# A change to a kernel

A Trainium2 kernel in Tile for eight cores. Each change is traced through the code before it is run; then its result is given, and at the end why.

## The inputs

From the reference program:

~~~python
D_MODEL = 1024
BATCH = 1
SEQ = 512
DEPTH = 1
D_MIX = D_MODEL
D_ATTN = D_MIX // 2
N_ATTN_HEADS = 8
HEAD_DIM = D_ATTN // N_ATTN_HEADS
D_CONV = D_MIX - D_ATTN
CONV_WIDTH = 31
Q_BLOCK = 128
D_IN_PROJ = 3 * D_ATTN + N_ATTN_HEADS + 2 * D_CONV
N_KEYS = 128
N_EXPERTS = N_KEYS * N_KEYS
PEER_HEADS = 8
PEER_QUERY_DIM = 256
PEER_HALF = PEER_QUERY_DIM // 2
PEER_TOPK = 16
PEER_CHUNK = 128
D_PLE = 256
EPS = 1e-6
LN_EPS = 1e-5
kernel_name = "hymba_fox_conformer_peer_layer"
_drawn_inputs = setup_float32
def setup_float32(seed: int = 0) -> dict:
    key = jax.random.key(0)
    ks = jax.random.split(key, 24)
    f32 = jnp.float32
    nrm = lambda k, shape, sc: jax.random.normal(k, shape, f32) * sc
    gain = lambda k, shape: 1.0 + 0.05 * jax.random.normal(k, shape, f32)
    L = DEPTH
    return {
        "x": nrm(ks[0], (BATCH, SEQ, D_MODEL), 1.0),
        "p": nrm(ks[1], (DEPTH, BATCH, SEQ, D_PLE), 1.0),
        "ln_mix": gain(ks[2], (L, D_MODEL)),
        "w_in": nrm(ks[3], (L, D_MODEL, D_IN_PROJ), D_MODEL ** -0.5),
        "b_fgate": 2.0 + 0.5 * jax.random.normal(ks[4], (L, N_ATTN_HEADS), f32),
        "q_norm": gain(ks[5], (L, HEAD_DIM)),
        "k_norm": gain(ks[6], (L, HEAD_DIM)),
        "conv_w": nrm(ks[7], (L, CONV_WIDTH, 1, D_CONV), CONV_WIDTH ** -0.5),
        "conv_b": nrm(ks[8], (L, D_CONV), 0.02),
        "conv_ln_g": gain(ks[9], (L, D_CONV)),
        "conv_ln_b": nrm(ks[10], (L, D_CONV), 0.02),
        "attn_out_norm": gain(ks[11], (L, D_ATTN)),
        "conv_out_norm": gain(ks[12], (L, D_CONV)),
        "w_out": nrm(ks[13], (L, D_MIX, D_MODEL), D_MIX ** -0.5),
        "ln_ffn": gain(ks[14], (L, D_MODEL)),
        "w_peer_q": nrm(ks[15], (L, D_MODEL, PEER_HEADS * PEER_QUERY_DIM), D_MODEL ** -0.5),
        "sub_keys1": nrm(ks[16], (L, N_KEYS, PEER_HALF), PEER_HALF ** -0.5),
        "sub_keys2": nrm(ks[17], (L, N_KEYS, PEER_HALF), PEER_HALF ** -0.5),
        "expert_u": nrm(ks[18], (L, N_EXPERTS, D_MODEL), D_MODEL ** -0.5),
        "expert_v": nrm(ks[19], (L, N_EXPERTS, D_MODEL), PEER_HEADS ** -0.5),
        "ln_pl": gain(ks[20], (L, D_MODEL)),
        "w_pl_gate": nrm(ks[21], (L, D_MODEL, D_MODEL), D_MODEL ** -0.5),
        "w_pl_proj": nrm(ks[22], (L, D_PLE, D_MODEL), D_PLE ** -0.5),
    }
def setup_float32(seed=0):
    import zlib
    import numpy as np
    out = dict(_drawn_inputs(seed))
    spreads = {}
    factors = {'conv_ln_b': 3.472, 'ln_pl': 8.0}
    for name, (base, spread) in spreads.items():
        noise = np.random.default_rng([zlib.crc32(name.encode()), seed]).standard_normal(out[name].shape)
        drawn = base * np.exp(spread * noise) if base else spread * noise
        out[name] = __import__('jax').numpy.asarray(drawn.astype(out[name].dtype))
    for name, factor in factors.items():
        out[name] = (out[name] * factor).astype(out[name].dtype)
    return out
def setup_inputs():
    return {k: jnp.asarray(v).astype(jnp.bfloat16) for k, v in setup_float32(0).items()}
~~~

## The kernel

This version passes the check below. Parts that the changes do not touch are left out, as marked.

~~~python
import numpy as np
import ml_dtypes
import concourse.bass as bass
import concourse.tile as tile
from concourse import mybir
F32 = mybir.dt.float32
BF = mybir.dt.bfloat16
I32 = mybir.dt.int32
AF = mybir.ActivationFunctionType
OP = mybir.AluOpType
AX = mybir.AxisListType
PSUM = bass.MemoryType.PSUM
GROUPS = [list(range(8))]
ALL = ("core_a", "core_b", "hbm")
def input_shard_spec():
    return {
        "b_fgate": (None, ALL),
# ... lines 18 to 20 left out
        "expert_v": (None, ALL, None),
    }
def bc(ap, axis, n):
    u = ap.unsqueeze(axis)
    shape = list(u.shape)
    shape[axis] = n
# ... lines 27 to 33 stand in the diff
    out = outs[0]
    ET = mybir.EngineType
    order = tc.manual_schedule(engines={ET.PE, ET.DVE, ET.Activation, ET.SP})
    order.__enter__()
    S.preload_act_table_set("natural_log_exp_and_others")
    pid = G.partition_id()
    def after(inst, dep):
        tc.add_manual_dep(inst.ins, dep.ins.name,
                          mybir.DependencyInfo(mybir.DependencyClass.Sync, mybir.DependencyReason.DATA), reason="order")
        return inst
    def behind(inst, dep):
        tc.add_manual_dep(inst.ins, dep.ins.name,
                          mybir.DependencyInfo(mybir.DependencyClass.NoSync, mybir.DependencyReason.DATA), reason="order")
# ... lines 47 to 52 stand in the diff
    def t_(shape, dt, name, a=None, b=None):
        a, b = LIFE.get(name, (0, 5)) if a is None else (a, b)
        size = int(np.prod(shape[1:])) * (4 if dt in (F32, I32) else 2)
        size = -(-size // 64) * 64
        off = 0
        for lo, hi in sorted((lo, hi) for lo, hi, pa_, pb_ in placed if pa_ <= b and a <= pb_):
            if off + size <= lo:
                break
            off = max(off, hi)
        placed.append((off, off + size, a, b))
        return sb.tile(list(shape), dt, name=name, offset=off)
    def PA(shape=(128, 512), dt=F32):
        return pa.tile(list(shape), dt, name="pa_t", tag="pa")
    def PB(shape=(128, 512), dt=F32):
        return pb.tile(list(shape), dt, name="pb_t", tag="pb")
# ... lines 68 to 85 left out
    code = np.zeros(NC_, np.int32)
    for a0, na, nb, off in SEGS:
# ... lines 88 to 93 left out
    ci_d = nc.inline_tensor(np.ascontiguousarray(ci), name="cst_i")
    x = ins["x"][0]
    xT = t_((128, 8, 512), BF, "xT")
    def colraw(name, src, n, eng):
        tb = t_((128, n), BF, name + "_b")
        with nc.allow_non_contiguous_dma(reason="gain column"):
            eng.dma_start(tb[:], src.rearrange("(c p) -> p c", p=128))
        return tb
# ... lines 102 to 105 left out
    gmix_b = colraw("gmix", ins["ln_mix"][0], 8, D)
    D.dma_start_transpose(xT[:, :, 0:256], x[0:256, :])
    S.dma_start_transpose(xT[:, :, 256:512], x[256:512, :])
    win = t_((128, 8, 324), BF, "win")
    w_in = ins["w_in"][0].rearrange("(c p) n -> p c n", p=128)
    with nc.allow_non_contiguous_dma(reason="one gate column"):
        G.dma_start(win[:, :, 320:321], w_in[:, :, bass.ds(pid + 1536, 1)])
    for n, base in enumerate([0, 512, 1024, 1544, 2056]):
        G.dma_start(win[:, :, n * 64:(n + 1) * 64], w_in[:, :, bass.ds(pid * 64 + base, 64)])
    cb = t_(cbf.shape, BF, "cb")
    D.dma_start(cb[:], cb_d[:, :])
    ident = cb[:, 0:128]
    neg = cb[:, 128:256]
    selj_t = cb[:, 256:512].rearrange("p (j m) -> p j m", j=4)
# ... lines 120 to 136 stand in the diff
    with nc.allow_non_contiguous_dma(reason="conv bias"):
        cbias_b = t_((64, 1), BF, "cbias_b")
        G.dma_start(cbias_b[:], ins["conv_b"].rearrange("a c -> c a"))
# ... lines 140 to 167 stand in the diff
    G.iota(iotam[:], [[1, 128], [0, 16]], base=0, channel_multiplier=0, allow_small_or_imprecise_dtypes=True)
    wq = t_((128, 8, 2048), BF, "wq")
    wq_d = ins["w_peer_q"][0].rearrange("(c p) n -> p c n", p=128)
    def warm(n):
        wps = PB((128, 512))
        for _ in range(n):
            T.matmul(wps[:], wsc[:, 0:128], wsc[:], start=True, stop=True)
    wsc = t_((128, 512), BF, "wsc")
    V.memset(wsc[:], 0.0)
    warm(20)
    eps6 = t_((128, 1), F32, "eps6")
    V.memset(eps6[:], 1e-6)
    mhalf = t_((128, 1), F32, "mhalf")
    V.memset(mhalf[:], -0.5)
    one = t_((128, 1), F32, "one")
    V.memset(one[:], 1.0)
    uT = t_((128, 544), BF, "uT")
    V.memset(uT[:], 0.0)
    qkn = t_((128, 4, 2, 72), BF, "qkn")
    V.memset(qkn[:, :, 0, 64:67], 1.0)
    lf = t_((128, 2, 4), F32, "lf")
    V.memset(lf[:, 1, :], 0.0)
    gmix = colf("gmix", gmix_b, 8)
    xg = t_((128, 8, 512), BF, "xg")
    xsq = t_((128, 8, 512), BF, "xsq")
    zf = t_((128, 4, 320), F32, "zf")
    sqk = t_((128, 4, 128), F32, "sqk")
    ssk = t_((128, 4, 2), F32, "ssk")
    rs_ps = PB((128, 2, 4))
    def x_half(hf):
        hs = slice(hf * 256, hf * 256 + 256)
# ... lines 199 to 205 stand in the diff
        for c in range(8):
            T.matmul(rs_ps[:, 0, i:i + 1], xsq[:, c, i * 128:(i + 1) * 128], ones_b[:, 0:1], start=(c == 0), stop=(c == 7))
    def z_mm(i):
        zp = PA((128, 320))
        for c in range(8):
            T.matmul(zp[:], xg[:, c, i * 128:(i + 1) * 128], win[:, c, 0:320], start=(c == 0), stop=(c == 7))
        return zp
    def z_out(i, zp):
        S.activation(sqk[:, i, :], zp[:, 0:128], AF.Square)
        S.activation(zf[:, i, :], zp[:], AF.Copy)
    def z_red(i):
        V.tensor_reduce(ssk[:, i, :], sqk[:, i, :].rearrange("p (a d) -> p a d", a=2), AX.X, OP.add)
    x_half(0)
# ... lines 219 to 232 stand in the diff
    sums(2)
    sums(3)
    z2 = z_mm(2)
    z3 = z_mm(3)
    warm(4)
# ... lines 238 to 243 stand in the diff
    r = t_((128, 4), F32, "r")
    S.activation(r[:], ms[:], AF.Ln)
    S.activation(r[:], r[:], AF.Exp, scale=-0.5)
    epq = t_((128, 4), F32, "epq")
    V.tensor_scalar(epq[:], ms[:], 64e-6, None, OP.mult)
    fl = t_((128, 4), F32, "fl")
    V.tensor_tensor(fl[:], rs_ps[:, 1, :], r[:], OP.mult)
    V.tensor_scalar(fl[:], fl[:], bff[:, 0:1], None, OP.add)
    fa = t_((128, 4), F32, "fa")
    V.scalar_tensor_tensor(fa[:], fl[:], -1.0, fl[:], OP.mult, OP.min)
    S.activation(fa[:], fa[:], AF.Exp)
    S.activation(fa[:], fa[:], AF.Ln, bias=one[:])
    z_out(2, z2)
# ... lines 257 to 262 stand in the diff
        V.tensor_tensor(lf[:, 1, i:i + 1], lf[:, 1, i - 1:i], lf[:, 0, i - 1:i], OP.add)
# ... lines 264 to 269 stand in the diff
    S.activation(ssk[:], ssk[:], AF.Ln, scale=1.0 / 64)
    S.activation(ssk[:], ssk[:], AF.Exp, scale=-0.5)
    V.tensor_tensor(ag[:, 2:4, :], zf[:, 2:4, 192:320], bc(r[:, 2:4], 2, 128), OP.mult)
    eg = t_((128, 4, 64), F32, "eg")
    V.tensor_scalar(eg[:], ag[:, :, 64:128], -1.0, 40.0, OP.mult, OP.min)
    S.activation(eg[:], eg[:], AF.Exp)
    S.activation(eg[:], eg[:], AF.Ln, bias=one[:])
    S.activation(eg[:], eg[:], AF.Exp, scale=-1.0)
    Fn = t_((128, 4), F32, "Fn")
    qt0 = t_((128, 4, 64), F32, "qt0")
    zqk = zf[:, :, 0:128].rearrange("p i (a d) -> p i a d", a=2)
    V.tensor_scalar(Fn[:], F_ps[:], -1.0, None, OP.mult)
    V.tensor_tensor(qt0[:], zqk[:, :, 0, :], bc(ssk[:, :, 0], 2, 64), OP.mult)
# ... lines 283 to 287 left out
    ud = t_((128, 4, 2, 64), BF, "ud")
# ... lines 289 to 292 left out
    qaT = t_((67, 512), BF, "qaT")
    kaT = t_((67, 512), BF, "kaT")
# ... lines 295 to 306 left out
    vn = t_((128, 4, 64), BF, "vn")
    ysa = t_((128, 4, 64), BF, "ysa")
    ysc = t_((128, 4, 64), BF, "ysc")
    pes = [t_((128, 512), BF, "pe%d" % i) for i in range(4)]
    pTs = [t_((128, 512), BF, "pT%d" % i) for i in range(4)]
    nm = t_((128, 4), F32, "nm")
    sm = t_((128, 4), F32, "sm")
    rc = t_((128, 4), F32, "rc")
    cps = PA((64, 512))
    def conv(m0, m1):
        for m in range(m0, m1):
            T.matmul(cps[:], dw[:, m, :], uT[:, 2 * m:2 * m + 512], start=(m == 0), stop=(m == 15))
    sps = {}
    def a_s(i):
        W = (i + 1) * 128
        sp = PA((128, 512))
        T.matmul(sp[:, 0:W], qaT[:, i * 128:(i + 1) * 128], kaT[:, 0:W], start=True, stop=False)
        T.matmul(sp[:, W - 128:W], ident, neg, start=False, stop=True)
        V.tensor_reduce(nm[:, i:i + 1], sp[:, 0:W], AX.X, OP.max, negate=True)
        S.activation(pes[i][:, 0:W], sp[:, 0:W], AF.Exp, bias=nm[:, i:i + 1], accum_out=sm[:, i:i + 1])
    def a_t(i):
        tp = PB((128, 512), BF)
        for kb in range(i + 1):
            T.transpose(tp[:, kb * 128:(kb + 1) * 128], pes[i][:, kb * 128:(kb + 1) * 128], ident)
        V.tensor_copy(pTs[i][:, 0:(i + 1) * 128], tp[:, 0:(i + 1) * 128])
    def a_v(i):
        op = PB((128, 64))
        for kb in range(i + 1):
            T.matmul(op[:], pTs[i][:, kb * 128:(kb + 1) * 128], vn[:, kb, :], start=(kb == 0), stop=(kb == i))
        sps[i] = op
# ... lines 337 to 365 stand in the diff
            (recv,) = cc.sems
            inc = cc.remote_dma_broadcast_einops(dst, src, remote_sem=recv, **kw)
            cc.wait_inc(recv, inc, acquire=[dst])
    yrc = t_((128, 4, 64), BF, "yrc")
    exch(yrc[:].rearrange("p i c -> p (i c)"), ysc[:].rearrange("p i c -> p (i c)"), "e1c", rearrange="R (S j) c -> S (R j) c")
    a_v(2)
    a_o(2)
    a_t(3)
    a_v(3)
    a_o(3)
    yra = t_((128, 4, 64), BF, "yra")
    exch(yra[:].rearrange("p i c -> p (i c)"), ysa[:].rearrange("p i c -> p (i c)"), "e1a", rearrange="R (S j) c -> S (R j) c")
# ... lines 378 to 391 stand in the diff
    stp = PB((128, 2, 4))
    T.matmul(stp[:].rearrange("p a i -> p (a i)"), selm, st[:].rearrange("p a i -> p (a i)"), start=True, stop=True)
    mo = t_((128, 2, 4), F32, "mo")
    V.tensor_scalar(mo[:], stp[:], 1.0 / 512, None, OP.mult)
    rv = t_((128, 4), F32, "rv")
    mu2 = t_((128, 4), F32, "mu2")
    V.tensor_tensor(mu2[:], mo[:, 1, :], mo[:, 1, :], OP.mult)
    V.tensor_tensor(mu2[:], mo[:, 0, :], mu2[:], OP.subtract)
    V.tensor_scalar(rv[:], mu2[:], 0.0, 1e-5, OP.max, OP.add)
    S.activation(rv[:], rv[:], AF.Ln)
    S.activation(rv[:], rv[:], AF.Exp, scale=-0.5)
    t0 = t_((128, 4, 64), F32, "t0")
    V.tensor_tensor(t0[:], yrc[:], bc(mo[:, 1, :], 2, 64), OP.subtract)
# ... lines 405 to 408 left out
    e0 = t_((128, 4, 64), F32, "e0")
# ... lines 410 to 413 left out
    s1 = t_((128, 4), F32, "s1")
# ... lines 415 to 418 left out
    ra = t_((128, 4), F32, "ra")
# ... lines 420 to 423 left out
    yn = t_((128, 4, 128), BF, "yn")
    ta = t_((128, 4, 64), F32, "ta")
    V.tensor_tensor(ta[:], yra[:], bc(ra[:], 2, 64), OP.mult)
    s2 = t_((128, 4), F32, "s2")
# ... lines 428 to 431 left out
    rcv = t_((128, 4), F32, "rcv")
    S.activation(rcv[:], sp2[:], AF.Ln, bias=eps6[:], scale=1.0 / 512)
    S.activation(rcv[:], rcv[:], AF.Exp, scale=-0.5)
    V.tensor_tensor(t0[:], t0[:], bc(gains[:, 1, :], 1, 4), OP.mult)
    V.tensor_tensor(yn[:, :, 0:64], ta[:], bc(gains[:, 0, :], 1, 4), OP.mult)
    V.tensor_tensor(yn[:, :, 64:128], t0[:], bc(rcv[:], 2, 64), OP.mult)
    yT = t_((128, 8, 4, 16), BF, "yT")
    tp = PB((128, 4, 128), BF)
    for i in range(4):
        T.transpose(tp[:, i, :], yn[:, i, :], ident)
    V.tensor_copy(yT[:].rearrange("p r i j -> p i r j"), tp[:].rearrange("p i (r j) -> p i r j", r=8))
    for n in range(8):
        for R in range(8):
            T.matmul(hp[:, n, :], wo[:, R, n * 128:(n + 1) * 128], yT[:, R, :, :].rearrange("p i j -> p (i j)"),
# ... lines 446 to 454 stand in the diff
    gffn = colf("gffn", gffn_b, 8)
    gpl = colf("gpl", gpl_b, 8)
    hg = t_((128, 8, 64), F32, "hg")
    V.tensor_tensor(hg[:], hp[:], bc(gffn[:], 2, 64), OP.mult)
    h_nat(0, 3)
    ssp = PB((128, 64))
    for n in range(8):
        T.matmul(ssp[:], ones_b, hsq[:, n, :], start=(n == 0), stop=(n == 7))
    h_nat(3, 8)
    rb = t_((128, 64), F32, "rb")
    S.activation(rb[:], ssp[:], AF.Ln, bias=eps6[:], scale=1.0 / 1024)
    S.activation(rb[:], rb[:], AF.Exp, scale=-0.5)
    S.preload_act_table_set("gelu_apprx_tanh_and_others")
    xn = t_((128, 8, 64), BF, "xn")
    V.tensor_tensor(xn[:], hg[:], bc(rb[:], 1, 8), OP.mult)
    V.tensor_copy(hT[:], hp[:])
# ... lines 471 to 477 stand in the diff
    for i in range(2, 4):
        D.dma_start_transpose(UT[:, :, i * 512:(i + 1) * 512], eu[i * 512:(i + 1) * 512, :])
    qT = t_((128, 2, 2, 8, 32), BF, "qT")
    for hh in range(2):
        qp = PB((128, 8, 64))
        for m in range(8):
            col = (hh * 8 + m) * 128
            for c in range(8):
                T.matmul(qp[:, m, :], wq[:, c, col:col + 128], xn[:, c, :], start=(c == 0), stop=(c == 7))
        for f in range(2):
            dstv = qT[:, f, :, hh * 4:(hh + 1) * 4, :].rearrange("p a h t -> p h a t")
# ... lines 489 to 493 left out
    vv = t_((128, 16, 1024), BF, "vv")
# ... lines 495 to 497 left out
    wp = t_((128, 2, 1024), BF, "wp")
    D.dma_start(wp[:], ins["w_pl_proj"][0].rearrange("(c p) n -> p c n", p=128))
    wg = t_((128, 8, 1024), BF, "wg")
    D.dma_start(wg[:], ins["w_pl_gate"][0].rearrange("(c p) n -> p c n", p=128))
    ha = t_((128, 16, 4, 8, 16), BF, "ha")
    def u_block(e):
        up = PA((128, 8, 64))
        for c in range(8):
            T.matmul(up[:], UT[:, c, e * 128:(e + 1) * 128], xall[:, :, c, :], start=(c == 0), stop=(c == 7))
        S.activation(ha[:, e, :, :, :], up[:].rearrange("p r (i j) -> p i r j", i=4), AF.Gelu_apprx_tanh)
    s_all = []
    for a in range(2):
        s_ps = PB((128, 2, 2, 128))
        for f in range(2):
            for rr in range(2):
                T.matmul(s_ps[:, f, rr, :], qT[:, f, a, 4 * rr:4 * rr + 4, :].rearrange("p h t -> p (h t)"),
# ... lines 514 to 573 stand in the diff
        V.reciprocal(zs[:], zs[:])
        V.tensor_tensor(val[:, 2, :].rearrange("p (r k) -> p r k", r=2), eg2[:], bc(zs[:], 2, 16), OP.mult)
        vT = wk.tile([128, 3, 32], BF, name="vT")
        V.transpose(vT[:].rearrange("p n k -> p (n k)"), val[:].rearrange("p n k -> p (n k)"))
        return vT
    galls = []
    def g_chunk(a, vT, ch, gsend):
        ts = slice(ch * 16, ch * 16 + 16)
        p1 = wk.tile([128, 128, 16], BF, name="p1")
        p2 = wk.tile([128, 128, 16], BF, name="p2")
        V.tensor_tensor(p2[:], iotam[:], bc(vT[:, 1, ts], 1, 128), OP.is_equal)
        V.tensor_tensor(p1[:], iotam[:], bc(vT[:, 0, ts], 1, 128), OP.is_equal)
        V.tensor_tensor(p1[:], p1[:], bc(vT[:, 2, ts], 1, 128), OP.mult)
        for q4 in range(4):
            gp = PB((128, 4, 128))
            for tt in range(4):
                k = q4 * 4 + tt
                T.matmul(gp[:, tt, :], p2[:, :, k], p1[:, :, k], start=True, stop=True)
            t0_ = ch * 16 + q4 * 4
            S.activation(gsend[:, :, :, t0_:t0_ + 4].rearrange("p c i t -> p t (c i)"), gp[:], AF.Copy)
    def g_send(a, gsend):
        gall = t_((128, 8, 16, 32), BF, "gall%d" % a)
        exch(gall[:].rearrange("p r i t -> p r (i t)"), gsend[:].rearrange("p s i t -> p s (i t)"), "e3%d" % a,
             rearrange="R p S f -> S p R f")
        galls.append(gall)
    def mul_tile(j):
        g = galls[j // 2][:].rearrange("p r e (i j) -> p i e r j", i=2)[:, j % 2]
# ... lines 601 to 619 stand in the diff
            T.matmul(ps0[:], lw, vv[:, e, 0:512], start=(e == 0), stop=(e == 15))
            T.matmul(ps1[:], lw, vv[:, e, 512:1024], start=(e == 0), stop=(e == 15))
# ... lines 622 to 628 stand in the diff
    u_block(2)
    vT0 = topk_b(*tk0)
    for e in range(3, 8):
        u_block(e)
    g_chunk(0, vT0, 0, gsends[0])
    u_block(8)
    u_block(9)
    g_chunk(0, vT0, 1, gsends[0])
    g_send(0, gsends[0])
    tk1 = topk_a(1)
    u_block(10)
    u_block(11)
    vT1 = topk_b(*tk1)
    u_block(12)
    u_block(13)
# ... lines 644 to 721 stand in the diff
~~~

## The check

Each version is built for the chip and then run in the instruction-level simulator with its race detector on. The run must end, and the outputs must be finite and agree with the reference within bounds. A version can fail by a data race, a semaphore race, a deadlock, NaN or inf, wrong values, a read of memory that it has not written, or a refusal by the build. The simulator fills memory that was never written with NaN and refuses most reads of bytes that still belong to an earlier tile. Tile gives a tile its slot at its first write; tiles of one tag take their slots in the order in which the code first writes them, while other ready work may be reordered; a deadlock over slots is found when the kernel is built. The race detector takes semaphore waits and drains, with what follows from them, as order. Queue order serves between TensorE's matmuls and transposes, except in the row-tile case below; on another engine it does not order a compute instruction's write after an earlier compute instruction's read, whatever the distance. It also counts as data races, when nothing orders them, two engines on one PSUM bank and 32-partition quadrant, reads included; two matmuls from different row tiles of one tiling mode into one bank and quadrant; and two Pool instructions in which different Q7 cores both read or both write the same 16 partitions, the cores being counted from each operand's start partition. A wait on an engine's compute instruction covers its earlier compute instructions. Most reads of SBUF or PSUM bytes last written under another tensor's name are refused, padding included.

## Change 1, to the kernel above

~~~diff
--- before.py
+++ after.py
@@ -27,7 +27,7 @@
     return u.to_broadcast(shape)
 SEGS = [(0, 1, 16, 0), (1, 1, 8, 16), (2, 2, 5, 24), (4, 4, 3, 34), (8, 8, 1, 46)]
 NC_ = 54
-LIFE = {'gmix_b': (0, 0), 'gmix': (0, 0), 'qkg': (0, 0), 'bfg': (0, 0), 'cwb': (0, 0), 'cbias_b': (0, 0), 'cbias': (0, 0), 'xT': (0, 0), 'win': (0, 0), 'xsq': (0, 0), 'zf': (0, 0), 'ms': (0, 0), 'r': (0, 0), 'sqk': (0, 0), 'ssk': (0, 0), 'epq': (0, 0), 'qkn': (0, 0), 'qt0': (0, 0), 'qkgain': (0, 0), 'vn': (0, 0), 'fl': (0, 0), 'bff': (0, 0), 'fa': (0, 0), 'lf': (0, 0), 'Fn': (0, 0), 'ag': (0, 0), 'eg': (0, 0), 'ud': (0, 0), 'qaT': (0, 0), 'kaT': (0, 0), 'uT': (0, 0), 'cwf': (0, 0), 'dw': (0, 0), 'cvT': (0, 0), 'ysend': (0, 1), 'gains': (0, 1), 'yrecv': (1, 1), 'sq': (1, 1), 'st': (1, 1), 'mo': (1, 1), 'ra': (1, 1), 'mu2': (1, 1), 'yn': (1, 1), 't0': (1, 1), 'e0': (1, 1), 'ta': (1, 1), 's2': (1, 1), 'rcv': (1, 1), 'hsq': (1, 1), 'rb': (1, 1), 'hg': (1, 1), 'wo': (0, 1), 'xo': (0, 1), 'po': (0, 4), 'wp': (2, 4), 'yT': (1, 1), 'pT2': (0, 0), 'xn': (1, 1.5), 'wq': (0, 1.5), 'UT': (0, 3), 'xall': (1, 3), 'k12T': (0, 5), 'qT': (1.5, 5), 'iotam': (0, 5), 'iota_i': (0, 5), 'cit': (0, 5), 'ha': (2, 5), 'vv': (2, 5), 'wg': (2, 5), 'precv': (3.5, 5), 'oall': (5, 5), 'h2p': (3.5, 5), 'h2T': (3.5, 5), 'h2g': (3.5, 5), 'h2s': (3.5, 5), 'r2': (3.5, 5), 'th': (3.5, 5), 'osend': (3.5, 5), 'hT': (1, 5), 'hnat': (1, 5), 'pph': (1, 5), 'xg': (0, 0), 'gsend0': (2, 4), 'gsend1': (4, 4), 'gall0': (2.5, 4), 'gall1': (4, 5), 'pe0': (0, 0), 'pe1': (0, 0), 'pe2': (0, 0), 'pe3': (0, 0), 'pT0': (0, 0), 'pT1': (0, 0), 'pT2_': (0, 0), 'pT3': (0, 0), 'nm': (0, 0), 'sm': (0, 0), 'rc': (0, 0), 'sqc': (1, 1), 'sqa': (1, 1), 'rv': (1, 1), 's1': (1, 1), 'ysa': (0, 1), 'ysc': (0, 1), 'yrc': (1, 1), 'yra': (1, 1), 'arrived': (1, 5), 'ppT': (4, 4)}
+LIFE = {'gmix_b': (0, 0), 'gmix': (0, 0), 'qkg': (0, 0), 'bfg': (0, 0), 'cwb': (0, 0), 'cbias_b': (0, 0), 'cbias': (0, 0), 'xT': (0, 0), 'win': (0, 0), 'xsq': (0, 0), 'zf': (0, 0), 'ms': (0, 0), 'r': (0, 0), 'sqk': (0, 0), 'ssk': (0, 0), 'epq': (0, 0), 'qkn': (0, 0), 'qt0': (0, 0), 'qkgain': (0, 0), 'vn': (0, 0), 'fl': (0, 0), 'bff': (0, 0), 'fa': (0, 0), 'lf': (0, 0), 'Fn': (0, 0), 'ag': (0, 0), 'eg': (0, 0), 'ud': (0, 0), 'qaT': (0, 0), 'kaT': (0, 0), 'uT': (0, 0), 'cwf': (0, 0), 'dw': (0, 0), 'cvT': (0, 0), 'ysend': (0, 1), 'gains': (0, 1), 'yrecv': (1, 1), 'sq': (1, 1), 'st': (1, 1), 'mo': (1, 1), 'ra': (1, 1), 'mu2': (1, 1), 'yn': (1, 1), 't0': (1, 1), 'e0': (1, 1), 'ta': (1, 1), 's2': (1, 1), 'rcv': (1, 1), 'hsq': (1, 1), 'rb': (1, 1), 'hg': (1, 1), 'wo': (0, 1), 'xo': (0, 1), 'po': (0, 4), 'wp': (2, 4), 'yT': (1, 1), 'pT2': (0, 0), 'xn': (1, 1.5), 'wq': (0, 1.5), 'UT': (0, 3), 'xall': (1, 3), 'k12T': (0, 5), 'qT': (1.5, 5), 'iotam': (0, 5), 'iota_i': (0, 5), 'cit': (0, 5), 'ha': (2, 5), 'vv': (2, 5), 'wg': (2, 5), 'precv': (3.5, 5), 'oall': (5, 5), 'h2p': (3.5, 5), 'h2T': (3.5, 5), 'h2g': (3.5, 5), 'h2s': (3.5, 5), 'r2': (3.5, 5), 'th': (3.5, 5), 'osend': (3.5, 5), 'hT': (1, 5), 'hnat': (1, 5), 'pph': (1, 5), 'xg': (0, 0), 'gsend0': (2, 4), 'gsend1': (2, 4), 'gall0': (2, 4), 'gall1': (2, 5), 'pe0': (0, 0), 'pe1': (0, 0), 'pe2': (0, 0), 'pe3': (0, 0), 'pT0': (0, 0), 'pT1': (0, 0), 'pT2_': (0, 0), 'pT3': (0, 0), 'nm': (0, 0), 'sm': (0, 0), 'rc': (0, 0), 'sqc': (1, 1), 'sqa': (1, 1), 'rv': (1, 1), 's1': (1, 1), 'ysa': (0, 1), 'ysc': (0, 1), 'yrc': (1, 1), 'yra': (1, 1), 'arrived': (1, 5), 'ppT': (4, 4), 'oall0': (4.5, 5), 'oall1': (4.5, 5)}
 def kernel(tc: tile.TileContext, ins: dict, outs: list) -> None:
     nc = tc.nc
     V, S, G, T, D = nc.vector, nc.scalar, nc.gpsimd, nc.tensor, nc.sync
@@ -47,6 +47,7 @@
         return inst
     sb = tc.alloc_tile_pool(name="sb", bufs=1)
     wk = tc.alloc_tile_pool(name="wk", bufs=2)
+    wk1 = tc.alloc_tile_pool(name="wk1", bufs=1)
     pa = tc.alloc_tile_pool(name="pa", bufs=4, space=PSUM)
     pb = tc.alloc_tile_pool(name="pb", bufs=4, space=PSUM)
     placed = []
@@ -120,17 +121,17 @@
     iota16 = cb[:, 512:768].rearrange("p (j k) -> p j k", j=16)
     ones_b = cb[:, 768:896]
     i2s = cb[:, 896:960]
+    bfg = t_((128, 1), BF, "bfg")
+    G.dma_start(bfg[:], ins["b_fgate"][0].partition_broadcast(128))
+    qkg = t_((128, 2, 64), BF, "qkg")
+    G.dma_start(qkg[:, 0, :], ins["q_norm"][0].partition_broadcast(128))
+    G.dma_start(qkg[:, 1, :], ins["k_norm"][0].partition_broadcast(128))
     cwb = t_((128, 16), BF, "cwb")
     G.memset(cwb[:], 0.0)
     cw_d = ins["conv_w"][0, :, 0, :]
     with nc.allow_non_contiguous_dma(reason="conv taps"):
         G.dma_start(cwb[0:64, :], cw_d[0:31:2, :].rearrange("w c -> c w"))
         G.dma_start(cwb[64:128, 0:15], cw_d[1:31:2, :].rearrange("w c -> c w"))
-    bfg = t_((128, 1), BF, "bfg")
-    G.dma_start(bfg[:], ins["b_fgate"][0].partition_broadcast(128))
-    qkg = t_((128, 2, 64), BF, "qkg")
-    G.dma_start(qkg[:, 0, :], ins["q_norm"][0].partition_broadcast(128))
-    G.dma_start(qkg[:, 1, :], ins["k_norm"][0].partition_broadcast(128))
     cft = t_(cf.shape, F32, "cft")
     G.dma_start(cft[:], cf_d[:, :])
     tri, ones_f, selm = cft[:, 0:128], cft[:, 128:256], cft[:, 256:384]
@@ -140,28 +141,11 @@
     xo = t_((64, 1024), BF, "xo")
     po = t_((64, 256), BF, "po")
     pin = ins["p"][0, 0]
-    for j in range(4):
-        G.dma_start(xo[j * 16:(j + 1) * 16, :], x[bass.ds(pid * 16 + j * 128, 16), :])
-    for j in range(4):
-        G.dma_start(po[j * 16:(j + 1) * 16, :], pin[bass.ds(pid * 16 + j * 128, 16), :])
+    G.dma_start(xo[:].rearrange("(i j) n -> i j n", i=4), x.rearrange("(i p) n -> i p n", p=128)[:, bass.ds(pid * 16, 16), :])
+    G.dma_start(po[:].rearrange("(i j) n -> i j n", i=4), pin.rearrange("(i p) n -> i p n", p=128)[:, bass.ds(pid * 16, 16), :])
     UT = t_((128, 8, 2048), BF, "UT")
     eu = ins["expert_u"][0]
     k12T = t_((128, 2, 128), BF, "k12T")
-    for i in range(2):
-        D.dma_start_transpose(UT[:, :, i * 512:(i + 1) * 512], eu[i * 512:(i + 1) * 512, :])
-    D.dma_start_transpose(k12T[:, 0:1, :], ins["sub_keys1"][0])
-    D.dma_start_transpose(k12T[:, 1:2, :], ins["sub_keys2"][0])
-    gains = t_((128, 4, 64), BF, "gains")
-    for n, nm in enumerate(["attn_out_norm", "conv_out_norm", "conv_ln_g", "conv_ln_b"]):
-        D.dma_start(gains[:, n, :], bc(ins[nm][0].rearrange("(r c) -> r c", r=8), 1, 16))
-    wo = t_((128, 8, 1024), BF, "wo")
-    w_out = ins["w_out"][0]
-    D.dma_start(wo[0:64, :, :], w_out[0:512, :].rearrange("(r p) n -> p r n", p=64))
-    D.dma_start(wo[64:128, :, :], w_out[512:1024, :].rearrange("(r p) n -> p r n", p=64))
-    gffn_b = colraw("gffn", ins["ln_ffn"][0], 8, D)
-    gpl_b = colraw("gpl", ins["ln_pl"][0], 8, D)
-    cit = t_((128, 2 * NC_), I32, "cit")
-    D.dma_start(cit[:], ci_d[:, :])
     iota_i = t_((128, 4, 128), I32, "iota_i")
     G.iota(iota_i[:], [[0, 4], [1, 128]], base=0, channel_multiplier=0)
     iotam = t_((128, 128, 16), BF, "iotam")
@@ -199,7 +183,7 @@
         for c in range(8):
             V.tensor_scalar(xg[:, c, hs], xT[:, c, hs], gmix[:, c:c + 1], None, OP.mult)
         S.activation(xsq[:, 0:5, hs], xT[:, 0:5, hs], AF.Square)
-        V.tensor_tensor(xsq[:, 5:8, hs], xT[:, 5:8, hs], xT[:, 5:8, hs], OP.mult)
+        return V.tensor_tensor(xsq[:, 5:8, hs], xT[:, 5:8, hs], xT[:, 5:8, hs], OP.mult)
     def sums(i):
         for c in range(8):
             T.matmul(rs_ps[:, 1, i:i + 1], xg[:, c, i * 128:(i + 1) * 128], win[:, c, 320:321], start=(c == 0), stop=(c == 7))
@@ -219,14 +203,26 @@
     sums(0)
     sums(1)
     warm(8)
-    x_half(1)
+    x_done = x_half(1)
+    for i in range(2):
+        d = D.dma_start_transpose(UT[:, :, i * 512:(i + 1) * 512], eu[i * 512:(i + 1) * 512, :])
+        if i == 0:
+            after(d, x_done)
+    D.dma_start_transpose(k12T[:, 0:1, :], ins["sub_keys1"][0])
+    D.dma_start_transpose(k12T[:, 1:2, :], ins["sub_keys2"][0])
+    gains = t_((128, 4, 64), BF, "gains")
+    for n, nm in enumerate(["attn_out_norm", "conv_out_norm", "conv_ln_g", "conv_ln_b"]):
+        D.dma_start(gains[:, n, :], bc(ins[nm][0].rearrange("(r c) -> r c", r=8), 1, 16))
+    wo = t_((128, 8, 1024), BF, "wo")
+    w_out = ins["w_out"][0]
+    D.dma_start(wo[0:64, :, :], w_out[0:512, :].rearrange("(r p) n -> p r n", p=64))
+    D.dma_start(wo[64:128, :, :], w_out[512:1024, :].rearrange("(r p) n -> p r n", p=64))
+    gffn_b = colraw("gffn", ins["ln_ffn"][0], 8, D)
+    gpl_b = colraw("gpl", ins["ln_pl"][0], 8, D)
+    cit = t_((128, 2 * NC_), I32, "cit")
+    D.dma_start(cit[:], ci_d[:, :])
     bff = t_((128, 1), F32, "bff")
     V.tensor_copy(bff[:], bfg[:])
-    qkgain = t_((128, 64), F32, "qkgain")
-    V.tensor_tensor(qkgain[:], qkg[:, 0, :], qkg[:, 1, :], OP.mult)
-    V.tensor_scalar(qkgain[:], qkgain[:], 0.125, None, OP.mult)
-    dw = t_((128, 16, 64), BF, "dw")
-    V.tensor_tensor(dw[:], bc(i2s, 1, 16), bc(cwb[:], 2, 64), OP.mult)
     cbias = t_((64, 1), F32, "cbias")
     z0 = z_mm(0)
     z1 = z_mm(1)
@@ -238,6 +234,9 @@
     z_out(0, z0)
     z_out(1, z1)
     z_red(0)
+    qkgain = t_((128, 64), F32, "qkgain")
+    V.tensor_tensor(qkgain[:], qkg[:, 0, :], qkg[:, 1, :], OP.mult)
+    V.tensor_scalar(qkgain[:], qkgain[:], 0.125, None, OP.mult)
     z_red(1)
     ms = t_((128, 4), F32, "ms")
     V.tensor_scalar(ms[:], rs_ps[:, 0, :], 1.0 / 1024, 1e-6, OP.mult, OP.add)
@@ -257,6 +256,8 @@
     z_out(3, z3)
     ag = t_((128, 4, 128), F32, "ag")
     V.tensor_scalar(fl[:], fl[:], 0.0, None, OP.min)
+    dw = t_((128, 16, 64), BF, "dw")
+    V.tensor_tensor(dw[:], bc(i2s, 1, 16), bc(cwb[:], 2, 64), OP.mult)
     V.tensor_tensor(ag[:, 0:2, :], zf[:, 0:2, 192:320], bc(r[:, 0:2], 2, 128), OP.mult)
     V.tensor_tensor(lf[:, 0, :], fl[:], fa[:], OP.subtract)
     for i in range(1, 4):
@@ -264,6 +265,7 @@
     F_ps = PB((128, 4))
     T.matmul(F_ps[:], tri, lf[:, 0, :], start=True, stop=False)
     T.matmul(F_ps[:], ones_f, lf[:, 1, :], start=False, stop=True)
+    warm(4)
     z_red(2)
     z_red(3)
     V.tensor_tensor(ssk[:], ssk[:], bc(epq[:], 2, 2), OP.add)
@@ -337,29 +339,28 @@
     def a_o(i):
         V.reciprocal(rc[:, i:i + 1], sm[:, i:i + 1])
         V.tensor_scalar(ysa[:, i, :], sps[i][:], rc[:, i:i + 1], None, OP.mult)
-    conv(0, 2)
+    conv(0, 4)
     a_s(0)
-    conv(2, 4)
+    conv(4, 8)
     a_s(1)
-    conv(4, 8)
+    conv(8, 12)
     V.tensor_copy(cbias[:], cbias_b[:])
     V.tensor_tensor(vn[:], zf[:, :, 128:192], bc(r[:], 2, 64), OP.mult)
     a_t(0)
+    conv(12, 16)
     a_s(2)
-    conv(8, 12)
-    a_t(1)
-    conv(12, 16)
     cvT = t_((64, 512), BF, "cvT")
     S.activation(cvT[:], cps[:], AF.Identity, bias=cbias[:])
+    a_t(1)
     a_v(0)
-    a_o(0)
-    a_s(3)
-    a_t(2)
-    a_v(1)
     tc_ = PB((128, 4, 64), BF)
     for i in range(4):
         T.transpose(tc_[:, i, :], cvT[:, i * 128:(i + 1) * 128], ident[0:64, 0:64])
     V.tensor_copy(ysc[:], tc_[:])
+    a_s(3)
+    a_o(0)
+    a_v(1)
+    a_t(2)
     a_o(1)
     def exch(dst, src, stream, **kw):
         with tc.collective(replica_groups=GROUPS, shared_outs=[dst], sems=1, stream=stream) as cc:
@@ -378,14 +379,16 @@
     hp = PA((128, 8, 64))
     for n in range(8):
         T.matmul(hp[:, n, :], xo[:, n * 128:(n + 1) * 128], ident[0:64, 0:64], start=(n == 0), stop=False)
-    hn_ps = PA((128, 512))
-    for half in range(2):
-        T.matmul(hn_ps[half * 64:half * 64 + 64, :], ident[0:64, 0:64], xo[:, half * 512:(half + 1) * 512], start=True, stop=False)
+    hn_ps = PA((128, 2, 256))
+    for g in range(2):
+        for q in range(4):
+            T.matmul(hn_ps[32 * q:32 * q + 32, g, :], ident[0:64, 32 * g:32 * g + 32], xo[:, q * 256:(q + 1) * 256],
+                     start=(g == 0), stop=False)
     sqc = t_((128, 4, 64), F32, "sqc")
     sqa = t_((128, 4, 64), F32, "sqa")
     first = S.activation(sqc[:], yrc[:], AF.Square)
     wq_loads = [D.dma_start(wq[:, i:i + 1, :], wq_d[:, i:i + 1, :]) for i in range(8)]
-    after(wq_loads[0], first)
+    after(wq_loads[1], first)
     st = t_((128, 2, 4), F32, "st")
     V.tensor_reduce(st[:, 1, :], yrc[:], AX.X, OP.add)
     V.tensor_reduce(st[:, 0, :], sqc[:], AX.X, OP.add)
@@ -446,9 +449,10 @@
                      start=False, stop=(R == 7 and n == 7))
     def h_nat(r0, r1):
         for R in range(r0, r1):
-            for half in range(2):
-                T.matmul(hn_ps[half * 64:half * 64 + 64, :], yT[:, R, :, :].rearrange("p i j -> p (i j)"),
-                         wo[:, R, half * 512:(half + 1) * 512], start=False, stop=(R == 7))
+            for g in range(2):
+                for q in range(4):
+                    T.matmul(hn_ps[32 * q:32 * q + 32, g, :], yT[:, R, 2 * g:2 * g + 2, :].rearrange("p i j -> p (i j)"),
+                             wo[:, R, q * 256:(q + 1) * 256], start=False, stop=(R == 7 and g == 1))
     hT = t_((128, 8, 64), F32, "hT")
     hsq = t_((128, 8, 64), BF, "hsq")
     S.activation(hsq[:], hp[:], AF.Square)
@@ -471,7 +475,7 @@
     xall = t_((128, 8, 8, 64), BF, "xall")
     exch(xall[:].rearrange("p r c t -> p r (c t)"), xn[:].rearrange("p c t -> p (c t)"), "e2",
          repeat="R p f -> S p R f")
-    hnat = t_((128, 512), F32, "hnat")
+    hnat = t_((128, 2, 256), F32, "hnat")
     V.tensor_copy(hnat[:], hn_ps[:])
     arrived = t_((1, 256), BF, "arrived")
     D.dma_start(arrived[:], xall[0:1, 0, 0:4, :])
@@ -514,60 +518,62 @@
                          k12T[:, f, :], start=True, stop=True)
         s_all.append(s_ps)
     def topk_a(a):
-        spk = wk.tile([128, 2, 2, 128], I32, name="spk")
-        s_ps = s_all[a]
-        V.scalar_tensor_tensor(spk[:].rearrange("p f r k -> p (f r k)"),
-                               s_ps[:].bitcast(I32).rearrange("p f r k -> p (f r k)"), ~127,
+        spk = wk1.tile([128, 4, 128], I32, name="spk")
+        V.scalar_tensor_tensor(spk[:].rearrange("p f k -> p (f k)"),
+                               s_all[a][:].bitcast(I32).rearrange("p f r k -> p (f r k)"), ~127,
                                iota_i[:].rearrange("p r k -> p (r k)"), OP.bitwise_and, OP.bitwise_or)
         spf = spk[:].bitcast(F32)
-        v12 = wk.tile([128, 2, 2, 16], F32, name="v12")
-        for f in range(2):
-            for rr in range(2):
-                V.max(v12[:, f, rr, 0:8], spf[:, f, rr, :])
-                sr = wk.tile([128, 128], F32, name="sr")
-                V.match_replace(sr[:], v12[:, f, rr, 0:8], spf[:, f, rr, :], -3e38)
-                V.max(v12[:, f, rr, 8:16], sr[:])
+        v12 = wk.tile([128, 4, 16], F32, name="v12")
+        sr = wk1.tile([128, 4, 128], F32, name="sr")
+        for b in range(4):
+            V.max(v12[:, b, 0:8], spf[:, b, :])
+        for b in range(4):
+            V.match_replace(sr[:, b, :], v12[:, b, 0:8], spf[:, b, :], -3e38)
+        for b in range(4):
+            V.max(v12[:, b, 8:16], sr[:, b, :])
+        ii = wk.tile([128, 4, 16], I32, name="ii")
+        ib = wk.tile([128, 4, 16], BF, name="ib")
         cand = wk.tile([128, 2, NC_], F32, name="cand")
-        for a0, na, nb, off in SEGS:
+        for n, (a0, na, nb, off) in enumerate(SEGS):
             V.tensor_tensor(cand[:, :, off:off + na * nb].rearrange("p r (a b) -> p r a b", a=na),
-                            bc(v12[:, 0, :, a0:a0 + na], 3, nb), bc(v12[:, 1, :, 0:nb], 2, na), OP.add)
+                            bc(v12[:, 0:2, a0:a0 + na], 3, nb), bc(v12[:, 2:4, 0:nb], 2, na), OP.add)
+            if n == 0:
+                V.tensor_scalar(ii[:], v12[:].bitcast(I32), 127, None, OP.bitwise_and)
+        V.tensor_copy(ib[:], ii[:])
         candp = wk.tile([128, 2, NC_], I32, name="candp")
         V.scalar_tensor_tensor(candp[:].rearrange("p r k -> p (r k)"),
                                cand[:].bitcast(I32).rearrange("p r k -> p (r k)"), ~255,
                                cit[:], OP.bitwise_and, OP.bitwise_or)
         cpf = candp[:].bitcast(F32)
         kk = wk.tile([128, 2, 16], F32, name="kk")
+        cr = wk.tile([128, 2, NC_], F32, name="cr")
         for rr in range(2):
             V.max(kk[:, rr, 0:8], cpf[:, rr, :])
-            cr = wk.tile([128, NC_], F32, name="cr")
-            V.match_replace(cr[:], kk[:, rr, 0:8], cpf[:, rr, :], -3e38)
-            V.max(kk[:, rr, 8:16], cr[:])
+        for rr in range(2):
+            V.match_replace(cr[:, rr, :], kk[:, rr, 0:8], cpf[:, rr, :], -3e38)
+        for rr in range(2):
+            V.max(kk[:, rr, 8:16], cr[:, rr, :])
         eg2 = wk.tile([128, 2, 16], F32, name="eg2")
-        V.tensor_tensor(eg2[:], kk[:], bc(kk[:, :, 0], 2, 16), OP.subtract)
-        return v12, kk, eg2
-    def topk_b(v12, kk, eg2):
-        S.activation(eg2[:], eg2[:], AF.Tanh, scale=0.5)
-        ii = wk.tile([128, 2, 2, 16], I32, name="ii")
-        V.tensor_scalar(ii[:], v12[:].bitcast(I32), 127, None, OP.bitwise_and)
-        ib = wk.tile([128, 2, 2, 16], BF, name="ib")
-        V.tensor_copy(ib[:], ii[:])
         abi = wk.tile([128, 2, 32], I32, name="abi")
         kki = kk[:].bitcast(I32).rearrange("p r k -> p (r k)")
         V.tensor_scalar(abi[:, 0, :], kki, 4, 15, OP.logical_shift_right, OP.bitwise_and)
         V.tensor_scalar(abi[:, 1, :], kki, 15, None, OP.bitwise_and)
-        abb = wk.tile([128, 2, 32], BF, name="abb")
-        V.tensor_copy(abb[:], abi[:])
+        V.tensor_tensor(eg2[:], kk[:], bc(kk[:, :, 0], 2, 16), OP.subtract)
+        abb = wk.tile([128, 4, 16], BF, name="abb")
+        V.tensor_copy(abb[:], abi[:].rearrange("p f (r k) -> p (f r) k", r=2))
+        return ib, abb, eg2
+    def topk_b(ib, abb, eg2):
+        S.activation(eg2[:], eg2[:], AF.Tanh, scale=0.5)
         val = wk.tile([128, 3, 32], BF, name="val")
-        for f in range(2):
-            oh = wk.tile([128, 2, 16, 16], BF, name="oh")
-            V.tensor_tensor(oh[:], bc(abb[:, f, :].rearrange("p (r k) -> p r k", r=2), 2, 16), bc(iota16, 1, 2), OP.is_equal)
-            oh2 = wk.tile([128, 2, 16, 16], BF, name="oh2")
-            V.tensor_tensor(oh2[:], oh[:], bc(ib[:, f, :, :], 3, 16), OP.mult)
-            with nc.allow_low_precision("exact small integers"):
-                V.tensor_reduce(val[:, f, :].rearrange("p (r k) -> p r k", r=2), oh2[:].rearrange("p r j k -> p r k j"), AX.X, OP.add)
+        oh = wk1.tile([128, 4, 16, 16], BF, name="oh")
+        V.tensor_tensor(oh[:], bc(abb[:], 2, 16), bc(iota16, 1, 4), OP.is_equal)
         den = wk.tile([128, 2, 16], F32, name="den")
         V.tensor_scalar(den[:], eg2[:], -1.0, 1.0, OP.mult, OP.add)
+        oh2 = wk1.tile([128, 4, 16, 16], BF, name="oh2")
+        V.tensor_tensor(oh2[:], oh[:], bc(ib[:], 3, 16), OP.mult)
         V.reciprocal(den[:], den[:])
+        with nc.allow_low_precision("exact small integers"):
+            V.tensor_reduce(val[:, 0:2, :].rearrange("p f (r k) -> p (f r) k", r=2), oh2[:].rearrange("p b j k -> p b k j"), AX.X, OP.add)
         V.scalar_tensor_tensor(eg2[:], eg2[:], 1.0, den[:], OP.add, OP.mult)
         zs = wk.tile([128, 2], F32, name="zs")
         V.tensor_reduce(zs[:], eg2[:], AX.X, OP.add)
@@ -601,19 +607,18 @@
         for e0_ in (0, 8):
             V.tensor_tensor(ha[:, e0_:e0_ + 8, j, :, :], ha[:, e0_:e0_ + 8, j, :, :], g[:, e0_:e0_ + 8], OP.mult)
     precv = t_((128, 4, 1024), BF, "precv")
-    def v_tile(j, split=False):
+    def v_half(j, half):
+        c = half * 512
+        psend = t_((128, 512), BF, "psendh%d" % half, 4.5, 5)
+        ps = PA((128, 512))
+        for e in range(16):
+            T.matmul(ps[:], ha[:, e, j, :, :].rearrange("p r j -> p (r j)"), vv[:, e, c:c + 512],
+                     start=(e == 0), stop=(e == 15))
+        S.activation(psend[:, 0:256], ps[:, 0:256], AF.Copy)
+        V.tensor_copy(psend[:, 256:512], ps[:, 256:512])
+        exch(precv[:, j, c:c + 512], psend[:], "r%d%d" % (j, half), rearrange="R (S j) f -> S (R j) f")
+    def v_tile(j):
         psend = wk.tile([128, 1024], BF, name="psend")
-        if split:
-            for half in range(2):
-                ps = PA((128, 512))
-                for e in range(16):
-                    T.matmul(ps[:], ha[:, e, j, :, :].rearrange("p r j -> p (r j)"), vv[:, e, half * 512:(half + 1) * 512],
-                             start=(e == 0), stop=(e == 15))
-                c = half * 512
-                S.activation(psend[:, c:c + 256], ps[:, 0:256], AF.Copy)
-                V.tensor_copy(psend[:, c + 256:c + 512], ps[:, 256:512])
-                exch(precv[:, j, c:c + 512], psend[:, c:c + 512], "r%d%d" % (j, half), rearrange="R (S j) f -> S (R j) f")
-            return
         ps0, ps1 = PA((128, 512)), PA((128, 512))
         for e in range(16):
             lw = ha[:, e, j, :, :].rearrange("p r j -> p (r j)")
@@ -622,7 +627,7 @@
         S.activation(psend[:, 0:512], ps0[:], AF.Copy)
         V.tensor_copy(psend[:, 512:1024], ps1[:])
         exch(precv[:, j, :], psend[:], "r%d" % j, rearrange="R (S j) f -> S (R j) f")
-    gsends = [t_((128, 8, 16, 32), BF, "gsend%d" % a) for a in range(2)]
+    gsends = [t_((128, 8, 16, 32), BF, "gsend0")] * 2
     tk0 = topk_a(0)
     u_block(0)
     u_block(1)
@@ -644,78 +649,88 @@
     u_block(14)
     g_chunk(1, vT1, 0, gsends[1])
     u_block(15)
+    g_chunk(1, vT1, 1, gsends[1])
+    g_send(1, gsends[1])
     mul_tile(0)
     mul_tile(1)
-    g_chunk(1, vT1, 1, gsends[1])
-    g_send(1, gsends[1])
     v_tile(0)
     ppT = t_((128, 2, 64), BF, "ppT")
     tp = PB((128, 2, 64), BF)
     for c in range(2):
         T.transpose(tp[:, c, :], po[:, c * 128:(c + 1) * 128], ident[0:64, 0:64])
     V.tensor_copy(ppT[:], tp[:])
-    pph = t_((128, 512), F32, "pph")
-    ppp = PB((128, 512))
+    mul_tile(2)
+    mul_tile(3)
+    v_tile(1)
+    pph = t_((128, 2, 256), F32, "pph")
+    ppp = PB((128, 2, 256))
     for c in range(2):
-        for half in range(2):
-            sl = slice(half * 64, half * 64 + 64)
-            T.matmul(ppp[sl, :], ppT[:, c, :], wp[:, c, half * 512:(half + 1) * 512], start=(c == 0), stop=(c == 1))
+        for g in range(2):
+            for q in range(4):
+                T.matmul(ppp[32 * q:32 * q + 32, g, :], ppT[:, c, 32 * g:32 * g + 32], wp[:, c, q * 256:(q + 1) * 256],
+                         start=(c == 0 and g == 0), stop=(c == 1 and g == 1))
     V.tensor_scalar(pph[:], ppp[:], 0.5, None, OP.mult)
     V.tensor_tensor(hnat[:], hnat[:], pph[:], OP.add)
-    v_tile(1)
-    mul_tile(2)
-    mul_tile(3)
+    ov = out[0].rearrange("(i r j) (q n) -> i q j r n", i=4, r=8, q=4)
+    def tail_a(g):
+        sl = slice(32 * g, 32 * g + 32)
+        pTp = PB((128, 8, 32))
+        for i in range(2):
+            j = 2 * g + i
+            for n in range(8):
+                T.matmul(pTp[:, n, i * 16:(i + 1) * 16], precv[:, j, n * 128:(n + 1) * 128],
+                         selj_t[:, j, j * 16:(j + 1) * 16], start=True, stop=True)
+        pnat = PB((128, 256))
+        for i in range(2):
+            j = 2 * g + i
+            for q in range(4):
+                T.matmul(pnat[32 * q:32 * q + 32, :], selj_t[:, j, sl], precv[:, j, q * 256:(q + 1) * 256],
+                         start=(i == 0), stop=(i == 1))
+        h2T = t_((128, 8, 32), F32, "h2T%d" % g, 4.5, 5)
+        h2g = t_((128, 8, 32), BF, "h2g%d" % g, 4.5, 5)
+        h2s = t_((128, 8, 32), BF, "h2s%d" % g, 4.5, 5)
+        V.tensor_tensor(h2T[:], hT[:, :, sl], pTp[:], OP.add)
+        S.activation(h2s[:], h2T[:], AF.Square)
+        V.tensor_tensor(h2g[:], h2T[:], bc(gpl[:], 2, 32), OP.mult)
+        h2p = t_((128, 256), F32, "h2p%d" % g, 4.5, 5)
+        V.tensor_tensor(h2p[:], hnat[:, g, :], pnat[:], OP.add)
+        return h2g, h2s, h2p
+    def tail_b(g, h2g, h2s, h2p, engs):
+        gps = PB((128, 256))
+        ss2 = PB((128, 1))
+        def gate(n0, n1):
+            for n in range(n0, n1):
+                for q in range(4):
+                    T.matmul(gps[32 * q:32 * q + 32, :], h2g[:, n, :], wg[:, n, q * 256:(q + 1) * 256],
+                             start=(n == 0), stop=(n == 7))
+        gate(0, 4)
+        for n in range(8):
+            for q in range(4):
+                T.matmul(ss2[32 * q:32 * q + 32, :], h2s[:, n, :], ones_b[:, 0:1], start=(n == 0), stop=(n == 7))
+        gate(4, 8)
+        r2 = wk.tile([128, 1], F32, name="r2")
+        V.tensor_scalar(r2[:], ss2[:], 4.0 / 1024, 4e-6, OP.mult, OP.add)
+        G.tensor_tensor(r2[:], r2[:], mhalf[:], OP.pow)
+        th = t_((128, 256), F32, "th%d" % g, 4.5, 5)
+        S.activation(th[:], gps[:], AF.Tanh, scale=r2[:])
+        V.tensor_tensor(th[:], th[:], pph[:, g, :], OP.mult)
+        osend = t_((128, 256), BF, "osend%d" % g, 4.5, 5)
+        V.tensor_tensor(osend[:], th[:], h2p[:], OP.add)
+        oall = t_((128, 8, 256), BF, "oall%d" % g)
+        exch(oall[:], osend[:], "e4%d" % g, repeat="R p f -> S p R f")
+        n = 0
+        for i in range(2):
+            for q in range(4):
+                p0 = q * 32 + i * 16
+                engs[n % len(engs)].dma_start(ov[2 * g + i, q], oall[p0:p0 + 16, :, :])
+                n += 1
     v_tile(2)
-    v_tile(3, split=True)
-    h2T = t_((128, 8, 64), F32, "h2T")
-    h2g = t_((128, 8, 64), BF, "h2g")
-    h2s = t_((128, 8, 2, 64), BF, "h2s")
-    pnat = PB((128, 512))
-    def natural(j):
-        for half in range(2):
-            T.matmul(pnat[half * 64:half * 64 + 64, :], selj_t[:, j, :], precv[:, j, half * 512:(half + 1) * 512],
-                     start=(j == 0), stop=(j == 3))
-    for js in ((0, 1, 2), (3,)):
-        c0, n_ = js[0] * 16, len(js) * 16
-        cs = slice(c0, c0 + n_)
-        pTp = PB((128, 8, n_))
-        for j in js:
-            for n in range(8):
-                T.matmul(pTp[:, n, j * 16 - c0:j * 16 - c0 + 16], precv[:, j, n * 128:(n + 1) * 128],
-                         selj_t[:, j, j * 16:(j + 1) * 16], start=True, stop=True)
-        V.tensor_tensor(h2T[:, :, cs], hT[:, :, cs], pTp[:], OP.add)
-        V.tensor_tensor(h2g[:, :, cs], h2T[:, :, cs], bc(gpl[:], 2, n_), OP.mult)
-        S.activation(h2s[:, :, :, cs], bc(h2T[:, :, cs], 2, 2), AF.Square)
-        if js[0] == 0:
-            for j in js:
-                natural(j)
-            warm(2)
-    ss2 = PB((128, 1))
-    for n in range(8):
-        T.matmul(ss2[:], h2s[:, n, :, :].rearrange("p a t -> p (a t)"), ones_b[:, 0:1], start=(n == 0), stop=(n == 7))
-    r2 = t_((128, 1), F32, "r2")
-    V.tensor_scalar(r2[:], ss2[:], 4.0 / 1024, 4e-6, OP.mult, OP.add)
-    G.tensor_tensor(r2[:], r2[:], mhalf[:], OP.pow)
-    gps = PA((128, 512))
-    for n in range(8):
-        for half in range(2):
-            T.matmul(gps[half * 64:half * 64 + 64, :], h2g[:, n, :], wg[:, n, half * 512:(half + 1) * 512],
-                     start=(n == 0), stop=(n == 7))
-    natural(3)
-    h2p = t_((128, 512), F32, "h2p")
-    V.tensor_tensor(h2p[:], hnat[:], pnat[:], OP.add)
-    th = t_((128, 512), F32, "th")
-    S.activation(th[:], gps[:], AF.Tanh, scale=r2[:])
-    V.tensor_tensor(th[:], th[:], pph[:], OP.mult)
-    osend = t_((128, 512), BF, "osend")
-    V.tensor_tensor(osend[:], th[:], h2p[:], OP.add)
-    oall = t_((128, 8, 512), BF, "oall")
-    exch(oall[:], osend[:], "e4", repeat="R p f -> S p R f")
-    ov = out[0].rearrange("(i r j) n -> i r j n", i=4, r=8)
-    for half in range(2):
-        for i in range(4):
-            p0 = half * 64 + i * 16
-            D.dma_start(ov[i, :, :, half * 512:(half + 1) * 512].rearrange("r j n -> j r n"), oall[p0:p0 + 16, :, :])
+    f0 = tail_a(0)
+    v_half(3, 0)
+    tail_b(0, *f0, (D,))
+    v_half(3, 1)
+    f1 = tail_a(1)
+    tail_b(1, *f1, (D, S))
     order.__exit__(None, None, None)
-    for p in (pb, pa, wk, sb):
+    for p in (pb, pa, wk1, wk, sb):
         p.release()
~~~

### Trace

1. The diff, in order.
   - LIFE: `gsend1`, `gall0` and `gall1` get wider spans, and `oall0`/`oall1` are added.
   - New pool `wk1`, bufs=1.
   - `bfg`/`qkg` loads move ahead of the taps.
   - The `xo`/`po` loads become one DMA each. UT[0:2], `k12T`, `gains`, `wo` and `cit` loads move after `x_half(1)`.
   - `qkgain` and `dw` move later, and `warm(4)` is added.
   - Attention is reordered.
   - `hn_ps`, `hnat`, `pph` become (128,2,256).
   - The `wq_loads` dependency moves to index 1.
   - `topk` is batched by four.
   - `v_half` replaces the split tile, one `gsend` serves both halves, and the tail is split in two by `g`.

2. Space. At spans 2–3 the large tiles are UT 32768, xall 8192, vv 32768, wg 16384, wp 4096, ha 16384 and three 8192 tiles (`gsend0`, `gall0`, `gall1`). With iotam, hT, hnat, pph, constants and the rest this is about 157 KB. `wk` holds p1/p2 16384, psend 4096 and a few KB of small tiles; `wk1` holds spk, sr, oh, oh2 at 2048 each, 8192. The sum is near 193 KB of about 208 KiB. First-fit gaps cannot be summed because some tiles are left out, so nothing points to a refusal.

3. Moved loads. `after(d, x_done)` makes SP wait for a Vector instruction that needs only `xT` and `gmix`. Their loads precede it on SP or Activation, so no cycle forms. `gains`, `wo`, `cit` and `gffn_b` are first read after their new places. The loop name `nm` is later rebound by `nm = t_(...)`. `qkgain` is written after `qkg` arrives, and `dw` before `conv(0, 4)`. `wq_loads[0]` loses an order edge that protected no bytes, since `wq` has span (0,1.5).

4. `xo[:].rearrange("(i j) n -> i j n", i=4)` as a DMA destination: does it reach 64 partitions? Dim 0 steps 16 rows four times, and dim 1 steps one row sixteen times. The Trainium skill's DMA page warns that a non-leading dim stepping whole partitions on the SBUF side builds but mis-addresses. Here, unlike that page's example `(k p) f -> p k f`, the two dims are adjacent: 16 steps of one row equal one outer step, so the destination is exactly 64 consecutive rows in order. It is one uniform partition dim if the lowering folds it. The source `[:, bass.ds(pid * 16, 16), :]` has rows i·128+pid·16+j, which matches partition i·16+j. Whether folding occurs is not printed, so this stays the main risk.

5. PSUM slots, first phase. The PB order is warm(20), `rs_ps`, warm(8), warm(4), `F_ps`, new warm(4). The sixth needs a released slot; `rs_ps` was last read by `ms` and `fl`, both ahead of `lf`, on which `F_ps` depends. No wait is circular.

6. Attention order. PA holds cps, sp0, sp1, sp2; sp3 is first written after `exp0` can finish. The Activation order is exp0, exp1, exp2, cvT, exp3, and cvT needs conv(12,16) and `cbias`, both issued earlier on their queues. PB takes tp0, tp1, op0, tc_, then op1 in the slot freed by `V.tensor_copy(pTs[0]…)` and tp2 in tp1's. `a_o(0)` now follows `nm3`, whose matmul precedes `a_v(1)` on TensorE. Each wait points backwards.

7. `hn_ps`. For g=0, q=0..3 `start` is true, clearing the bank in quadrant q. For g=1 start is false: the skill's PSUM page says a matmul without the first flag overwrites where the bit is clear, and columns 256–511 are clear then. `h_nat` with R=0, 3, 7 accumulates on both. `ppp` does the same with `start=(c == 0 and g == 0)`; c=1 adds. The output starts are partitions 0, 32, 64, 96 with M=32, legal column tiles, and every row tile starts at 0.

8. `topk_a`. Row b is f·2+rr, so `v12[:, 0:2]` is f=0 and `v12[:, 2:4]` f=1; `cand` shapes are [128,2,na,nb]. `ib` and `abb` both have order (f r) k. `oh` is [128,4,16,16] over j,k; the reduction over j writes `val[:, 0:2]`, and row 2 is written from `eg2`. Single-buffer `spk`, `sr`, `oh`, `oh2` are read only by Vector instructions ahead of their next writes.

9. `gsends = [...] * 2`: can `g_chunk(1, vT1, 0, …)` overwrite bytes still being sent? Tile tracks the remote send's read of `gsend0` as an access, so the Activation write waits for it. That send needs the peers' ready signals for `gall0`, and none of those needs chunk 1. `psend`, refilled every second tile, is reused by the same tracking.

10. `precv` may share UT's bytes. A peer's `r0` follows its receipt of `e31` from this core, which follows `u_block(15)` on Activation; ready signals also guard the destination. `gall1` at span 2 avoids UT and xall.

11. Tail. `h2T0`, `psendh0`, `th0` and `oall0` have span 4.5–5; possible owners of their bytes ending at 4 are `gsend0`, `gall0`, `wp`, `po`, `ppT`, all last read earlier in program order. `pnat` for g=0 uses j=0,1 and columns 0–31 of `selj_t`, matching hT's `sl`. `gps` and `ss2` have separate PB slots. `r2` is copied out of PSUM by Vector before Pool touches it. In `v_half`, Activation and Vector read one bank, which Tile serializes.

12. Output. Partition q·32+i·16+j carries token (2g+i)·128+r·16+j, columns q·256 up; `ov[2 * g + i, q]` is j, r, n of (16,8,256), matching `oall[p0:p0 + 16]`. All four token blocks and all four column quarters are stored once.

13. Weighing. The riskiest access is the two-dim partition view of `xo` and `po`. If not folded, most partitions stay unwritten and the transposing matmul into `hp` meets never-written bytes. The view equals one dense 64-row dim, which the row arithmetic in step 4 supports. Every other place closes on a line, so the forecast leans to a pass.

Verdict before the run: it passes the check (chance of passing: 66 in 100).

### Result

The version read memory that it had not written, or went out of bounds.

~~~text
concourse.bass_interp.WorkerFailure: Worker process crashed during simulation: 1 (exit code 1), 2 (exit code 1), 3 (exit code 1), 4 (exit code 1), 5 (exit code 1), 6 (exit code 1), 7 (exit code 1), 8 (exit code 1)
Worker 1 raised ValueError: xo_141: access pattern [[16384, 4], [1, 16384]] at element offset 0, with 2-byte elements, spans bytes [0, 32768) of each partition, counted from the tensor's first byte there, but the tensor's bytes there are [0, 2048). On trn2 a run past the end does not wrap into the next partition: it lands on whatever is allocated after the tensor in the same one. Keep the access inside the tensor, or allocate one tensor that covers the whole range
(The other workers' errors are in this exception's `raised`, and on stderr.)
~~~

## Trying a fix

Step 4 found it: the view `(i j) n -> i j n` of `xo` becomes [[16384, 4], [1, 16384]]. The dims j and n fold, not i and j, so only 4 partitions receive 32768 bytes each, against 2048 held. The `po` line repeats the slip; both need 16-row slices.

~~~diff
--- before.py
+++ after.py
@@ -142,6 +142,8 @@
     po = t_((64, 256), BF, "po")
     pin = ins["p"][0, 0]
-    G.dma_start(xo[:].rearrange("(i j) n -> i j n", i=4), x.rearrange("(i p) n -> i p n", p=128)[:, bass.ds(pid * 16, 16), :])
-    G.dma_start(po[:].rearrange("(i j) n -> i j n", i=4), pin.rearrange("(i p) n -> i p n", p=128)[:, bass.ds(pid * 16, 16), :])
+    for j in range(4):
+        G.dma_start(xo[j * 16:(j + 1) * 16, :], x[bass.ds(pid * 16 + j * 128, 16), :])
+    for j in range(4):
+        G.dma_start(po[j * 16:(j + 1) * 16, :], pin[bass.ds(pid * 16 + j * 128, 16), :])
     UT = t_((128, 8, 2048), BF, "UT")
     eu = ins["expert_u"][0]
~~~

Each of the eight loads names 16 partitions in dim 0 and stays within its row, 2048 bytes for `xo` and 512 for `po`; together they fill all 64 partitions of both tiles. No tile or space is added, only six more loads on the Pool queue. The build already went through, so slots and space held. What remains is a fault hidden behind this early stop, in the four-quadrant accumulation, the shared `gsend0` or the split tail; their order and indices close on recount. Chance of passing: 77 in 100.

The patched version passed the check.

The pass confirms that the 16-row slices of `xo` and `po` cure the fault; the patched version was not run on a chip. The two loops restore the lines that the change had merged, so the single load of each tile is given up and the rest of the change stands. The `po` line was mended together with `xo`, and no run showed it failing alone.

## Why change 1 failed

The deciding rule is in the Trainium skill's DMA page: the DGE takes the partition from dim 0 only and applies later steps inside that partition's row. Before the change each load named sixteen single rows in dim 0, and n alone ran along the row. On a chip the fault is real too: the same page records, measured on trn2, that such data lands in unrelated SBUF bytes.

The trace in hindsight. Step 4 went wrong. It named the right line and the right rule, then set the rule aside: "the two dims are adjacent: 16 steps of one row equal one outer step, so the destination is exactly 64 consecutive rows in order." That is flat row arithmetic, the reading the skill page rejects. It also rested on a lowering that might fold i and j, with nothing printed to support it. The source's i steps 128 rows and its j one row, so the source cannot fold to 64 uniform rows, and the destination was split only to match it. The removed lines, four DMAs each on `xo` and `po`, showed the legal form, and the patched version returns to it.

Step 13 repeats the error. The failure that it imagines, unwritten partitions met by the matmul, comes later than the actual one, an access out of bounds at the DMA itself.

Step 10 has a false reason that did not decide this run: "A peer's `r0` follows its receipt of `e31` from this core". `cc.wait_inc(recv, inc, acquire=[dst])` by default holds no engine; it delays that core's later accesses to `dst`. `v_tile(0)` needs `mul_tile(0)`, which reads `galls[0]`, filled by `e30`; `gall1`, filled by `e31`, is first read in `mul_tile(2)`, which stands after `v_tile(0)`. Of the two guards that step 10 gives for UT's bytes under `precv`, only the ready signals remain.

To carry over. When several DMAs are merged into one through a rearranged SBUF view, check that only dim 0 steps partitions: multiply out the later dims and compare the bytes with one partition's row. In an SBUF view, adjacent dims in flat row order are not a reason to expect dim 0 to fold. The same page exempts only a destination walked through a DGE shape register, which may step partitions in later dims.
